# A change to a kernel

A Trainium2 kernel in Tile for eight cores. Each change is traced through the code before it is run; then its result is given, and at the end why.

## The inputs

From the reference program:

~~~python
D_MODEL = 1024
BATCH = 1
SEQ = 512
DEPTH = 1
HEAD_DIM = 64
N_MIX_HEADS = D_MODEL // HEAD_DIM
HEADS_PER_MIXER = N_MIX_HEADS // 4
GROUP_WIDTH = HEADS_PER_MIXER * HEAD_DIM
Q_BLOCK = 128
MOBA_BLOCK = 256
MOBA_TOPK = 3
MLA_Q_RANK = D_MODEL // 4
MLA_KV_RANK = D_MODEL // 8
MLA_NOPE = HEAD_DIM
MLA_ROPE = HEAD_DIM // 2
MLA_V = HEAD_DIM
ROPE_THETA = 10000.0
DILATED_BRANCHES = ((128, 1), (512, 4), (2048, 16))
SWA_WINDOW = 128
SWA_KV_HEADS = 2
SWA_KV_WIDTH = SWA_KV_HEADS * HEAD_DIM
D_FF = 4 * D_MODEL
EPS = 1e-6
NEG = -1e30
COL_WIDTHS = (GROUP_WIDTH, GROUP_WIDTH, GROUP_WIDTH,
              MLA_Q_RANK, MLA_KV_RANK, MLA_ROPE,
              GROUP_WIDTH, GROUP_WIDTH, GROUP_WIDTH,
              GROUP_WIDTH, SWA_KV_WIDTH, SWA_KV_WIDTH)
IN_COLS = sum(COL_WIDTHS)
kernel_name = "hybrid_parallel_moba_mla_dilated_swa"
_drawn_inputs = setup_float32
def setup_float32(seed: int = 0) -> dict:
    key = jax.random.key(0)
    ks = jax.random.split(key, 24)
    f = jnp.float32
    H = HEADS_PER_MIXER
    w = lambda k, shape, fan_in: jax.random.normal(k, shape, f) * (fan_in ** -0.5)
    g = lambda k, shape: 1.0 + 0.02 * jax.random.normal(k, shape, f)
    return {
        "x": jax.random.normal(ks[0], (BATCH, SEQ, D_MODEL), f),
        "attn_norm_g": g(ks[1], (DEPTH, D_MODEL)),
        "w_in": w(ks[2], (DEPTH, D_MODEL, IN_COLS), D_MODEL),
        "moba_q_g": g(ks[3], (DEPTH, HEAD_DIM)),
        "moba_k_g": g(ks[4], (DEPTH, HEAD_DIM)),
        "mla_qlat_g": g(ks[5], (DEPTH, MLA_Q_RANK)),
        "mla_kvlat_g": g(ks[6], (DEPTH, MLA_KV_RANK)),
        "mla_w_uq": w(ks[7], (DEPTH, MLA_Q_RANK, H * (MLA_NOPE + MLA_ROPE)), MLA_Q_RANK),
        "mla_w_ukv": w(ks[8], (DEPTH, MLA_KV_RANK, H * (MLA_NOPE + MLA_V)), MLA_KV_RANK),
        "mla_q_g": g(ks[9], (DEPTH, MLA_NOPE + MLA_ROPE)),
        "mla_k_g": g(ks[10], (DEPTH, MLA_NOPE + MLA_ROPE)),
        "dil_q_g": g(ks[11], (DEPTH, HEAD_DIM)),
        "dil_k_g": g(ks[12], (DEPTH, HEAD_DIM)),
        "swa_q_g": g(ks[13], (DEPTH, HEAD_DIM)),
        "swa_k_g": g(ks[14], (DEPTH, HEAD_DIM)),
        "swa_sinks": 0.5 * jax.random.normal(ks[15], (DEPTH, H), f),
        "group_out_g": g(ks[16], (DEPTH, 4, GROUP_WIDTH)),
        "w_o": w(ks[17], (DEPTH, D_MODEL, D_MODEL), D_MODEL),
        "mlp_norm_g": g(ks[18], (DEPTH, D_MODEL)),
        "w_up": w(ks[19], (DEPTH, D_MODEL, D_FF), D_MODEL),
        "w_down": w(ks[20], (DEPTH, D_FF, D_MODEL), D_FF),
    }
def setup_float32(seed=0):
    import zlib
    import numpy as np
    out = dict(_drawn_inputs(seed))
    spreads = {}
    factors = {'moba_q_g': 8.0,
     'moba_k_g': 8.0,
     'mla_qlat_g': 7.415,
     'mla_kvlat_g': 4.609,
     'mla_q_g': 6.94,
     'mla_k_g': 7.186,
     'dil_q_g': 8.0,
     'dil_k_g': 8.0,
     'swa_q_g': 8.0,
     'swa_k_g': 8.0,
     'swa_sinks': 8.0,
     'group_out_g': 3.773,
     'mlp_norm_g': 3.826}
    for name, (base, spread) in spreads.items():
        noise = np.random.default_rng([zlib.crc32(name.encode()), seed]).standard_normal(out[name].shape)
        drawn = base * np.exp(spread * noise) if base else spread * noise
        out[name] = __import__('jax').numpy.asarray(drawn.astype(out[name].dtype))
    for name, factor in factors.items():
        out[name] = (out[name] * factor).astype(out[name].dtype)
    return out
def setup_inputs():
    return {k: jnp.asarray(v).astype(jnp.bfloat16) for k, v in setup_float32(0).items()}
~~~

## The kernel

This version passes the check below. Lines that stand in the diff are not repeated here, as marked.

~~~python
import numpy as np
import ml_dtypes
from contextlib import ExitStack
from concourse import mybir, bass
BF = mybir.dt.bfloat16
F16 = mybir.dt.float16
F32 = mybir.dt.float32
I32 = mybir.dt.int32
ACT = mybir.ActivationFunctionType
ALU = mybir.AluOpType
AXL = mybir.AxisListType
G8 = [list(range(8))]
EPS = 1e-6
NEG = -1e30
bf16 = ml_dtypes.bfloat16
def input_shard_spec():
    ab = ("core_a", "core_b")
    al = ("core_a", "core_b", "hbm")
    return {
        "mla_w_uq": (None, None, ab),
        "mla_w_ukv": (None, None, ab),
        "swa_sinks": (None, ab),
        "w_up": (None, None, al),
        "w_down": (None, al, None),
    }
def _consts():
    idx = np.arange(1, 13, dtype=np.float32).reshape(4, 3)
    slopes = np.exp2(-8.0 * idx / 12).astype(np.float32)
    i = np.arange(128)
    pos = np.arange(512).astype(np.float32)
    q, k = i[:, None], i[None, :]
    tri = np.where(k <= q, 0.0, NEG)
    prev = np.where(k > q, 0.0, NEG)
    dil = np.zeros((128, 512))
    for d in range(4):
        rel = q - k + d * 128
        c = ((rel <= 128) * 1 + (rel % 4 == 0) * 1 + (rel % 16 == 0) * 1) * (rel >= 0)
        dil[:, (3 - d) * 128:(4 - d) * 128] = np.where(c > 0, np.log(np.maximum(c, 1)), NEG)
    inv = 1.0 / (10000.0 ** (np.arange(0, 32, 2, dtype=np.float32) / 32))
    ang = pos[None, :] * inv[:, None]
# ... lines 41 to 47 stand in the diff
            for j in range(3):
# ... lines 49 to 55 stand in the diff
    for t in range(4):
        sel[p, t, t * 16 + p % 16] = 1
    dup = np.zeros((128, 128))
    for r in range(64):
        dup[64 + r, r % 32] = dup[64 + r, 32 + r % 32] = 1
    am = np.concatenate([prev, tri, dup[:, 0:64]], 1)
# ... lines 62 to 72 stand in the diff
    with ExitStack() as st_:
        st_.enter_context(tc.manual_schedule())
        sb = st_.enter_context(tc.sbuf_pool(name="sb", bufs=1))
        wk = st_.enter_context(tc.sbuf_pool(name="wk", bufs=2))
        ps = st_.enter_context(tc.psum_pool(name="ps", bufs=1))
        dma = nc.sync.dma_start
        pdma = nc.gpsimd.dma_start
        identt = sb.tile([128, 128], BF, name="ident")
        nc.scalar.dma_start(out=identt[:], in_=id_d[:, :])
        ident = identt[:]
        xb = sb.tile([128, 4, 1024], BF, name="xb")
        nc.scalar.dma_start(out=xb[:, 0, :], in_=x[0:128, :])
        grA = sb.tile([8, 128], BF, name="grA")
        nc.scalar.dma_start(out=grA[:], in_=ins["attn_norm_g"][0].rearrange("(k p) -> k p", p=128))
# ... lines 87 to 93 stand in the diff
        for m, nm in enumerate(("moba", "dil", "swa")):
            pdma(out=grR[m:m + 1, 0:64], in_=ins[nm + "_q_g"][:, :])
            pdma(out=grR[m:m + 1, 64:128], in_=ins[nm + "_k_g"][:, :])
        pdma(out=grM[0:1, 0:96], in_=ins["mla_q_g"][:, :])
        pdma(out=grM[1:2, 0:96], in_=ins["mla_k_g"][:, :])
        pdma(out=grL[0:8, :], in_=ins["mlp_norm_g"][0].rearrange("(k p) -> k p", p=128))
        gog = ins["group_out_g"][0].rearrange("(m2 bb) (h d) -> m2 bb h d", m2=2, h=4)
        for m2 in range(2):
            for bb in range(2):
                pdma(out=grL[8 + bb * 4:12 + bb * 4, m2 * 64:(m2 + 1) * 64], in_=gog[m2, bb])
        ones = sb.tile([128, 128], BF, name="ones")
        nc.vector.memset(ones[:], 1.0)
        ones = ones[:]
        warm = sb.tile([128, 512], BF, name="warm")
        nc.vector.memset(warm[:], 1.0)
        pid = nc.partition_id()
        h = pid // 2
        b = pid % 2
        xo = sb.tile([64, 1024], BF, name="xo")
        dma(out=xo[:], in_=x.rearrange("(t r a) c -> r t a c", t=4, r=8)[bass.ds(pid, 1)][0])
        wl = sb.tile([128, 8, 448], BF, name="wl")
        for kk in range(2):
            dma(out=wl[:, kk * 4:kk * 4 + 4, 0:416], in_=w_in[:, kk * 4:kk * 4 + 4, 768:1184])
        for i in range(1, 4):
            dma(out=xb[:, i, :], in_=x[i * 128:(i + 1) * 128, :])
        nc.scalar.preload_act_table_set("natural_log_exp_and_others")
        epsc = sb.tile([128, 1], F32, name="epsc")
        nc.vector.memset(epsc[:], EPS)
        bd64 = sb.tile([128, 128], BF, name="bd64")
        nc.vector.memset(bd64[:], 0.0)
        nc.vector.memset(bd64[0:64, 0:64], 1 / 64)
        nc.vector.memset(bd64[64:128, 64:128], 1 / 64)
# ... lines 126 to 137 stand in the diff
            for r, k in rows:
                nc.tensor.transpose(pg_[:, o:o + k], r, ident[0:k, 0:k])
                o += k
            nc.vector.tensor_copy(dst, pg_[:, 0:n])
        def dummies(n):
            pw = ps.tile([128, 512], F32, name="pw", tag="st", bufs=1)
            for _ in range(n):
# ... lines 145 to 164 stand in the diff
        soq = soi[:].bitcast(F32)[:, :, 64:66]
        wo = sb.tile([128, 2, 4, 1024], BF, name="wo")
        wu = sb.tile([128, 8, 512], BF, name="wu")
        wd = sb.tile([128, 4, 1024], BF, name="wd")
        gls = sb.tile([128, 384], BF, name="gls")
        def late_loads():
            dma(out=gls[:], in_=gl_d[:, :])
            wod = ins["w_o"][0].rearrange("(m2 bb h d) c -> m2 bb d h c", m2=2, bb=2, h=4)
            for bb in range(2):
                for m2 in range(2):
                    dma(out=wo[m2 * 64:(m2 + 1) * 64, bb], in_=wod[m2, bb])
            dma(out=wu[:], in_=ins["w_up"][0].rearrange("(k p) c -> p k c", p=128))
            dma(out=wd[:], in_=ins["w_down"][0].rearrange("(k p) c -> p k c", p=128))
        def rsq(dst, src, bias=None):
            ln = wk.tile([128, 512], F32, name="ln")
            if bias is None:
                nc.scalar.activation(ln[:], src, ACT.Ln)
# ... lines 182 to 188 stand in the diff
            yield
# ... lines 190 to 229 stand in the diff
            for j in range(nb):
                nc.tensor.transpose(pt[:, j, :], P[:, j * 128:(j + 1) * 128], ident)
# ... lines 232 to 239 stand in the diff
            for j in range(nb):
# ... lines 241 to 246 stand in the diff
        def pipeline(units):
            live = []
            units = list(units)
            while units or live:
                if units:
                    live.insert(0, units.pop(0))
                for u in list(live):
                    if next(u, "end") == "end":
                        live.remove(u)
        def role_a():
            wq = sb.tile([128, 8, 128], BF, name="wqA")
            dma(out=wq[:, :, 0:64], in_=w_in[:, :, bass.ds(h * 64 + 1952, 64)])
            dma(out=wq[:, :, 64:128], in_=w_in[:, :, bass.ds((h // 2) * 64 + 2208, 64)])
            wv = sb.tile([128, 8, 64], BF, name="wvA")
            dma(out=wv[:], in_=w_in[:, :, bass.ds((h // 2) * 64 + 2336, 64)])
            wukv = sb.tile([128, 128], BF, name="wukv")
            dma(out=wukv[:], in_=ins["mla_w_ukv"][0])
            wuq = sb.tile([128, 2, 128], BF, name="wuq")
            dma(out=wuq[:, :, 0:96], in_=ins["mla_w_uq"][0].rearrange("(k p) c -> p k c", p=128))
            am = sb.tile([128, 320], BF, name="am")
            dma(out=am[:], in_=am_d[:, :])
# ... lines 268 to 277 stand in the diff
            nc.gpsimd.tensor_copy(wuq[:, :, 112:128], wuq[:, :, 64:80])
            gr = sb.tile([128, 5], F32, name="gr")
            gains(gr[:], 5, (grM[:], 2), (grR[:], 3))
            gs = sb.tile([128, 2], F32, name="gsA")
            nc.gpsimd.tensor_scalar(gs[0:64, 1:2], gr[0:64, 4:5], 0.125, None, ALU.mult)
            nc.gpsimd.tensor_scalar(gs[:, 0:1], gr[:, 0:1], float(96 ** -0.5), None, ALU.mult)
# ... lines 284 to 343 stand in the diff
            bm = sb.tile([128, 640], BF, name="bm")
# ... lines 345 to 396 stand in the diff
            lno = sb.tile([64, 1], F32, name="lno")
# ... lines 398 to 446 stand in the diff
                role_b()
            identf = sb.tile([128, 128], F32, name="identf")
            nc.gpsimd.tensor_copy(identf[:], ident)
            gsumf = sb.tile([128, 128], F32, name="gsumf")
            nc.gpsimd.tensor_copy(gsumf[:], gls[:, 0:128])
# ... lines 452 to 457 stand in the diff
            nc.vector.tensor_copy(sq1[:].rearrange("p (t m) -> p t m", t=4), r1i[:].bitcast(F32)[:, :, 64:66])
            pg = ps.tile([128, 8], F32, name="pg", tag="st", bufs=1)
            nc.tensor.matmul(pg[:], gsumf[:], sq1[:], start=True, stop=True)
            lg = sb.tile([128, 8], F32, name="lg")
            nc.scalar.activation(lg[:], pg[:], ACT.Ln, bias=epsc[:], scale=1.0 / 256)
            rg = sb.tile([128, 8], F32, name="rg")
            nc.scalar.activation(rg[:], lg[:], ACT.Exp, scale=-0.5)
            dg = sb.tile([128, 8, 128], BF, name="dg")
            pot = ps.tile([128, 4, 128], F32, name="pot", tag="mm", bufs=3)
            for j in range(8):
                t, m2 = j // 2, j % 2
                if j % 4 == 3:
                    nc.scalar.activation(dg[:, j, :], ident, ACT.Copy, scale=rg[:, j:j + 1])
                else:
                    (nc.gpsimd if j % 4 == 2 else nc.vector).tensor_scalar(dg[:, j, :], ident, rg[:, j:j + 1], None, ALU.mult)
                nc.tensor.matmul(pot[m2 * 64:(m2 + 1) * 64, t, :], r1[:, t, m2 * 64:(m2 + 1) * 64], dg[:, j, :], start=True, stop=True)
            oT = sb.tile([128, 2, 4, 64], BF, name="oT")
            for bb in range(2):
                nc.vector.tensor_tensor(
                    oT[:, bb].rearrange("p h (t a) -> p t h a", t=4),
                    pot[:].rearrange("p t (h b a) -> p b t h a", h=4, b=2)[:, 1 - bb],
                    gl[:, 8 + bb * 4:12 + bb * 4].unsqueeze(1).unsqueeze(3).to_broadcast([128, 4, 4, 16]), ALU.mult)
            py = ps.tile([128, 8, 64], F32, name="py", tag="mm", bufs=3)
            xmT = sb.tile([128, 8, 64], F32, name="xmT")
            xs = [sb.tile([128, 4, 64], BF, name="xs%d" % j) for j in range(2)]
            for j in range(2):
                for f in range(j * 4, j * 4 + 4):
                    for bb in range(2):
                        for hh in range(4):
                            nc.tensor.matmul(py[:, f, :], wo[:, bb, hh, f * 128:(f + 1) * 128], oT[:, bb, hh], start=(bb + hh == 0), stop=(bb + hh == 4))
                fs = slice(j * 4, j * 4 + 4)
                nc.vector.tensor_tensor(xmT[:, fs, :], py[:, fs, :], xoT[:, fs, :], ALU.add)
                nc.vector.tensor_tensor(xs[j][:], xmT[:, fs, :], gl[:, j * 4:j * 4 + 4].unsqueeze(2).to_broadcast([128, 4, 64]), ALU.mult)
                inc = cc.remote_dma_broadcast_einops(ev[j][:].rearrange("p r k c -> p r (k c)"), xs[j][:].rearrange("p k c -> p (k c)"), remote_sem=S_[1 + j], repeat="R p f -> S p R f")
                cc.wait_inc(S_[1 + j], inc, acquire=[ev[j][:]])
            uT = sb.tile([128, 4, 512], BF, name="uT")
            tags = (("mm", 3), ("mm", 3), ("o", 2), ("o", 2))
            pus = [ps.tile([128, 512], F32, name="pu%d" % f, tag=tags[f][0], bufs=tags[f][1]) for f in range(4)]
            for kk in range(2):
                for f in range(4):
                    for k in range(kk * 4, kk * 4 + 4):
                        nc.tensor.matmul(pus[f][:].rearrange("p (r c) -> p r c", r=8), wu[:, k, f * 128:(f + 1) * 128], ev[k // 4][:, :, k % 4, :], start=(k == 0), stop=(k == 7))
            for f in range(4):
                ur = wk.tile([128, 512], BF, name="ur")
                nc.scalar.activation(ur[:].rearrange("p (t r a) -> p t r a", t=4, r=8), pus[f][:].rearrange("p (r t a) -> p t r a", r=8, t=4), ACT.Relu)
                nc.vector.tensor_tensor(uT[:, f, :], ur[:], ur[:], ALU.mult)
            sqx = sb.tile([128, 8, 64], BF, name="sqx")
            nc.scalar.activation(sqx[:].rearrange("p k c -> p (k c)"), xmT[:].rearrange("p k c -> p (k c)"), ACT.Square)
            pss = ps.tile([64, 1], F32, name="pss", tag="st", bufs=1)
            for k in range(8):
                nc.tensor.matmul(pss[:], sqx[:, k, :], ones[:, 0:1], start=(k == 0), stop=(k == 7))
            r2 = sb.tile([64, 1], F32, name="r2")
            nc.vector.tensor_scalar(r2[:], pss[:], 1.0 / 1024, EPS, ALU.mult, ALU.add)
            nc.vector.reciprocal(r2[:], r2[:])
            xm = sb.tile([64, 2, 512], F32, name="xm")
            for j in range(2):
                pxm = ps.tile([64, 4, 128], F32, name="pxm", tag="tp", bufs=2)
                for k in range(4):
                    nc.tensor.transpose(pxm[:, k, :], xmT[:, j * 4 + k, :], identf[:])
                nc.scalar.activation(xm[:, j, :], pxm[:].rearrange("p k c -> p (k c)"), ACT.Copy)
            pf = [ps.tile([64, 512], F32, name="pf%d" % j, tag="o", bufs=2) for j in range(2)]
            for t in range(4):
                part = wk.tile([128, 1024], BF, name="part", bufs=4)
                for hf in range(2):
                    pd = ps.tile([128, 512], F32, name="pd", tag="mm", bufs=3)
                    for f in range(4):
                        nc.tensor.matmul(pd[:], uT[:, f, t * 128:(t + 1) * 128], wd[:, f, hf * 512:(hf + 1) * 512], start=(f == 0), stop=(f == 3))
                    if hf == 0:
                        nc.vector.tensor_copy(part[:, 0:512], pd[:])
                    else:
                        nc.scalar.activation(part[:, 512:1024], pd[:], ACT.Copy)
                inc = cc.remote_dma_broadcast_einops(r3[t][:], part[:], remote_sem=S_[3 + t], rearrange="R (S a) c -> S (R a) c")
                cc.wait_inc(S_[3 + t], inc, acquire=[r3[t][:]])
            for t in range(4):
                for hf in range(2):
                    nc.tensor.matmul(pf[hf][:], sel[:, t, :], r3[t][:, hf * 512:(hf + 1) * 512], start=(t == 0), stop=(t == 3))
            fo = sb.tile([64, 1024], BF, name="fo")
            for hf in range(2):
                nc.vector.scalar_tensor_tensor(fo[:, hf * 512:(hf + 1) * 512], pf[hf][:], r2[:], xm[:, hf, :], ALU.mult, ALU.add)
            inc = cc.remote_dma_broadcast_einops(fa[:], fo[:], remote_sem=S_[7], repeat="R (t a) c -> S (R a) t c", sizes={"t": 4})
            cc.wait_inc(S_[7], inc, acquire=[fa[:]])
            for t in range(4):
                dma(out=out[t * 128:(t + 1) * 128, :], in_=fa[:, t, :])
~~~

## The check

Each version is built for the chip and then run in the instruction-level simulator with its race detector on. The run must end, and the outputs must be finite and agree with the reference within bounds. A version can fail by a data race, a semaphore race, a deadlock, NaN or inf, wrong values, a read of memory that it has not written, or a refusal by the build. The simulator fills memory that was never written with NaN and refuses most reads of bytes that still belong to an earlier tile. Tile gives a tile its slot at its first write; tiles of one tag take their slots in the order in which the code first writes them, while other ready work may be reordered; a deadlock over slots is found when the kernel is built. The race detector takes semaphore waits and drains, with what follows from them, as order. Queue order serves between TensorE's matmuls and transposes, except in the row-tile case below; on another engine it does not order a compute instruction's write after an earlier compute instruction's read, whatever the distance. It also counts as data races, when nothing orders them, two engines on one PSUM bank and 32-partition quadrant, reads included; two matmuls from different row tiles of one tiling mode into one bank and quadrant; and two Pool instructions in which different Q7 cores both read or both write the same 16 partitions, the cores being counted from each operand's start partition. A wait on an engine's compute instruction covers its earlier compute instructions. Most reads of SBUF or PSUM bytes last written under another tensor's name are refused, padding included.

## Change 1, to the kernel above

~~~diff
--- before.py
+++ after.py
@@ -41,7 +41,8 @@
     c, s = np.cos(ang), np.sin(ang)
     cs = np.concatenate([c, c, -s, s], 0).astype(np.float32)
     al = np.zeros((4, 9, 512), np.float32)
-    sl = np.zeros((4, 128, 4), np.float32)
+    ks = np.zeros((4, 6, 513), np.float32)
+    qs = np.ones((4, 6, 512), np.float32)
     for h in range(4):
         for m in range(3):
             v = (slopes[h, m] * pos).astype(np.float32)
@@ -49,7 +50,8 @@
                 hi = v.astype(np.float16).astype(np.float32)
                 al[h, m * 3 + j] = hi
                 v = v - hi
-        sl[h] = (slopes[h, 2] * pos).reshape(4, 128).T
+        ks[h, 0:3, 0:512] = qs[h, 3:6] = al[h, 6:9]
+        ks[h, 3:6, 512] = 1
     p = np.arange(128)
     g = (p[:, None] % 32 == p[None, :] % 32) * 1.0
     sel = np.zeros((128, 4, 64))
@@ -62,11 +64,11 @@
     bm = np.concatenate([tri, dil], 1)
     gl = np.concatenate([g, sel.reshape(128, 256)], 1)
     return (np.eye(128).astype(bf16), am.astype(bf16), bm.astype(bf16), gl.astype(bf16),
-            cs, al.astype(np.float16), sl)
+            cs, al[:, 0:6].astype(np.float16), ks.astype(np.float16), qs.astype(np.float16))
 def kernel(tc, ins, outs):
     nc = tc.nc
     out = outs[0][0]
-    id_d, am_d, bm_d, gl_d, cs_d, al_d, sl_d = [
+    id_d, am_d, bm_d, gl_d, cs_d, al_d, ks_d, qs_d = [
         nc.inline_tensor(a, name="kc%d" % i) for i, a in enumerate(_consts())]
     x = ins["x"][0]
     w_in = ins["w_in"][0].rearrange("(k p) c -> p k c", p=128)
@@ -87,7 +89,7 @@
         grK = sb.tile([3, 128], BF, name="grK")
         grR = sb.tile([3, 128], BF, name="grR")
         grM = sb.tile([2, 128], BF, name="grM")
-        sk = sb.tile([128, 1], BF, name="sk")
+        sk = sb.tile([65, 1], BF, name="sk")
         grL = sb.tile([16, 128], BF, name="grL")
         pdma(out=grK[0:1, :], in_=ins["mla_kvlat_g"][:, :])
         pdma(out=grK[1:3, :], in_=ins["mla_qlat_g"][0].rearrange("(k p) -> k p", p=128))
@@ -126,12 +128,14 @@
         ones96 = sb.tile([128, 128], BF, name="ones96")
         nc.vector.memset(ones96[:], 0.0)
         nc.vector.memset(ones96[0:96], 1.0)
-        latS = sb.tile([128, 4, 64], F16, name="latS")
-        nc.vector.memset(latS[0:64, 3, :], 0.0)
-        kT = [sb.tile([67, 512], F16, name="kT%d" % m) for m in range(2)]
-        qT = [sb.tile([67, 512], F16, name="qT%d" % m) for m in range(2)]
+        latSi = sb.tile([128, 4, 32], I32, name="latS")
+        latS = latSi[:].bitcast(F16)
+        nc.vector.memset(latSi[0:64, 3, :], 0)
+        kT = [sb.tile([70, 513], F16, name="kT%d" % m) for m in range(2)]
+        qT = [sb.tile([70, 512], F16, name="qT%d" % m) for m in range(2)]
         for m in range(2):
             nc.vector.memset(qT[m][64:67], 1.0)
+        nc.vector.memset(kT[0][0:64, 512:513], 0.0)
         def gains(dst, n, *rows):
             pg_ = ps.tile([128, 16], BF, name="pgf", tag="st", bufs=1)
             o = 0
@@ -145,20 +149,25 @@
                 nc.tensor.matmul(pw[:], ones, warm[:], start=True, stop=True)
         ga = sb.tile([128, 8], F32, name="ga")
         xg = sb.tile([128, 8, 4, 128], F16, name="xg")
-        ssx = sb.tile([128, 4], F32, name="ssx")
-        ee = sb.tile([128, 4], F32, name="ee")
-        lnx = sb.tile([128, 4], F32, name="lnx")
         rx = sb.tile([128, 4], F32, name="rx")
-        dE = sb.tile([128, 4, 128], BF, name="dE")
-        dE2 = dE[:].rearrange("p b c -> p (b c)")
+        def row_stats():
+            lt = latAi[:].bitcast(BF)
+            prx = ps.tile([128, 4], F32, name="prx", tag="st", bufs=1)
+            d3 = sb.tile([3, 512], BF, name="d3")
+            nc.gpsimd.tensor_copy(d3[:].rearrange("p (t r a) -> p t r a", t=4, r=8), lt[0:3, :, 3, :].rearrange("p r (t a) -> p t r a", t=4))
+            for i in range(4):
+                nc.tensor.matmul(prx[:, i:i + 1], d3[:, i * 128:(i + 1) * 128], ones[0:3, 0:1], start=True, stop=True)
+            lnx = sb.tile([128, 4], F32, name="lnx")
+            nc.scalar.activation(lnx[:], prx[:], ACT.Ln)
+            nc.scalar.activation(rx[:], lnx[:], ACT.Exp, scale=-0.5)
+            return d3
+        e3 = sb.tile([3, 128], BF, name="e3")
+        nc.vector.memset(e3[:], EPS)
         def x_T(i):
             tp = ps.tile([128, 8, 128], BF, name="tp", tag="tp", bufs=2)
             for k in range(8):
                 nc.tensor.transpose(tp[:, k, :], xb[:, i, k * 128:(k + 1) * 128], ident)
             nc.vector.tensor_tensor(xg[:, :, i, :], tp[:], ga[:].unsqueeze(2).to_broadcast([128, 8, 128]), ALU.mult)
-        def x_sq(i):
-            junk = wk.tile([128, 1024], BF, name="junk")
-            nc.scalar.activation(junk[:], xb[:, i, :], ACT.Square, accum_out=ssx[:, i:i + 1])
         xk = lambda k: xg[:, k].rearrange("p b c -> p (b c)")
         soi = sb.tile([128, 4, 66], I32, name="soi")
         so = soi[:].bitcast(BF)
@@ -182,7 +191,7 @@
             else:
                 nc.scalar.activation(ln[:], src, ACT.Ln, bias=bias)
             nc.scalar.activation(dst, ln[:], ACT.Exp, scale=-0.5)
-        def qk_pass(w, gq, gk, qT, kT):
+        def qk_pass(w, gq, gk, qT, kT, d3):
             pqk = ps.tile([128, 512], F32, name="pqk", tag="mm", bufs=3)
             for k in range(8):
                 nc.tensor.matmul(pqk[:], w[:, k, :], xk(k), start=(k == 0), stop=(k == 7))
@@ -190,40 +199,42 @@
             sqm = wk.tile([128, 512], BF, name="sq", tag="sq", bufs=3)
             nc.scalar.activation(sqm[:], pqk[:], ACT.Square)
             st = ps.tile([128, 512], F32, name="st", tag="st", bufs=1)
-            nc.tensor.matmul(st[:], ones, dE2, start=True, stop=False)
+            nc.tensor.matmul(st[:], e3[:], d3[:], start=True, stop=False)
             nc.tensor.matmul(st[:], bd64[:], sqm[:], start=False, stop=True)
             ri = wk.tile([128, 512], F32, name="rinv", tag="rinv")
             rsq(ri[:], st[:])
-            nc.vector.scalar_tensor_tensor(kT[0:64], pqk[64:128], gk, ri[64:128], ALU.mult, ALU.mult)
+            nc.vector.scalar_tensor_tensor(kT[0:64, 0:512], pqk[64:128], gk, ri[64:128], ALU.mult, ALU.mult)
             nc.vector.scalar_tensor_tensor(qT[0:64], pqk[0:64], gq, ri[0:64], ALU.mult, ALU.mult)
             yield
-        def v_rows(vt, wv, i):
-            pv = ps.tile([128, 64], F32, name="pv", tag="o", bufs=2)
-            for k in range(8):
-                nc.tensor.matmul(pv[:], xg[:, k, i, :], wv(k), start=(k == 0), stop=(k == 7))
-            nc.scalar.activation(vt, pv[:], ACT.Copy, scale=rx[:, i:i + 1])
-        def unit(m, t, qT, kT, vt, lo, mask, sink=None):
+        def v_rows(vt, wv):
+            pv = ps.tile([128, 4, 64], F32, name="pv", tag="o", bufs=2)
+            for i in range(4):
+                for k in range(8):
+                    nc.tensor.matmul(pv[:, i, :], xg[:, k, i, :], wv(k), start=(k == 0), stop=(k == 7))
+            nc.vector.tensor_tensor(vt, pv[:], rx[:].unsqueeze(2).to_broadcast([128, 4, 64]), ALU.mult)
+        def unit(m, t, qT, kT, vt, lo, mask, sink=False, rq=None):
             n = (t + 1 - lo) * 128
+            e = n + sink
             S = ps.tile([128, 512], F32, name="S", tag="mm", bufs=3)
             qs = qT[:, t * 128:(t + 1) * 128]
-            if mask.shape[-1] < n:
-                d = n - mask.shape[-1]
+            d = max(n - mask.shape[-1], 0)
+            if d:
                 nc.tensor.matmul(S[:, 0:d], qs, kT[:, lo * 128:lo * 128 + d], start=True, stop=True)
-            else:
-                d = 0
             nc.tensor.matmul(S[:, d:n], qs, kT[:, lo * 128 + d:(t + 1) * 128], start=True, stop=False)
             nc.tensor.matmul(S[:, d:n], ident, mask[:, mask.shape[-1] - (n - d):], start=False, stop=True)
+            if sink:
+                nc.tensor.matmul(S[:, n:e], qs, kT[:, 512:513], start=True, stop=True)
             yield
             nm = wk.tile([128, 1], F32, name="nm", bufs=4)
-            nc.vector.tensor_reduce(nm[:], S[:, 0:n], AXL.X, ALU.max, negate=True)
-            if sink is not None:
-                nc.vector.tensor_tensor(nm[:], nm[:], sink[1][:, t:t + 1], ALU.min)
+            nc.vector.tensor_reduce(nm[:], S[:, 0:e], AXL.X, ALU.max, negate=True)
+            if rq is not None:
+                nc.vector.tensor_tensor(nm[:], nm[:], rq[:, t:t + 1], ALU.mult)
             P = wk.tile([128, 512], BF, name="P", bufs=3)
             l = wk.tile([128, 1], F32, name="l", bufs=4)
-            nc.scalar.activation(P[:, 0:n], S[:, 0:n], ACT.Exp, bias=nm[:], accum_out=l[:])
-            if sink is not None:
-                es = wk.tile([128, 1], F32, name="es", bufs=4)
-                nc.scalar.activation(es[:], nm[:], ACT.Exp, bias=sink[0][:, t:t + 1])
+            if rq is not None:
+                nc.scalar.activation(P[:, 0:e], S[:, 0:e], ACT.Exp, bias=nm[:], scale=rq[:, t:t + 1], accum_out=l[:])
+            else:
+                nc.scalar.activation(P[:, 0:e], S[:, 0:e], ACT.Exp, bias=nm[:], accum_out=l[:])
             yield
             pt = ps.tile([128, 4, 128], BF, name="pt", tag="tp", bufs=2)
             nb = n // 128
@@ -232,8 +243,6 @@
             PT = wk.tile([128, 4, 128], BF, name="PT", bufs=3)
             nc.vector.tensor_copy(PT[:, 0:nb, :], pt[:, 0:nb, :])
             rl = wk.tile([128, 1], F32, name="rl", bufs=4)
-            if sink is not None:
-                nc.vector.tensor_tensor(l[:], l[:], es[:], ALU.add)
             nc.vector.reciprocal(rl[:], l[:])
             yield
             po = ps.tile([128, 64], F32, name="po", tag="o", bufs=2)
@@ -241,6 +250,7 @@
                 nc.tensor.matmul(po[:], PT[:, j, :], vt(lo + j), start=(j == 0), stop=(j == nb - 1))
             ov = so[:, t, m * 64:(m + 1) * 64]
             nc.scalar.activation(ov, po[:], ACT.Copy, scale=rl[:])
+            yield
             j2 = wk.tile([128, 64], BF, name="j2")
             nc.vector.scalar_tensor_tensor(j2[:], ov, 1.0, ov, ALU.mult, ALU.mult, accum_out=soq[:, t, m:m + 1])
             yield
@@ -268,10 +278,9 @@
             tri, prevtri, dup = am[:, 128:256], am[:, 0:256], am[:, 256:320]
             cs = sb.tile([128, 512], F32, name="cs")
             dma(out=cs[64:128], in_=cs_d[:, :])
-            dma(out=kT[0][64:67, :], in_=al_d[bass.ds(h, 1)][0][6:9, :])
-            sinkc = sb.tile([128, 4], F32, name="sinkc")
-            dma(out=sinkc[:], in_=sl_d[bass.ds(h, 1)][0])
-            dma(out=sk[:], in_=ins["swa_sinks"][0:1, :].to_broadcast([128, 1]))
+            dma(out=kT[0][64:70, :], in_=ks_d[bass.ds(h, 1)][0])
+            dma(out=qT[0][64:70, :], in_=qs_d[bass.ds(h, 1)][0])
+            dma(out=sk[64:65, :], in_=ins["swa_sinks"][0:1, :])
             nc.gpsimd.tensor_copy(grM[:, 96:112], grM[:, 80:96])
             nc.gpsimd.tensor_copy(grM[:, 112:128], grM[:, 64:80])
             nc.gpsimd.tensor_copy(wuq[:, :, 96:112], wuq[:, :, 80:96])
@@ -284,60 +293,57 @@
             gk1 = sb.tile([128, 1], F32, name="gk1")
             nc.gpsimd.memset(gk1[64:128], 1.0)
             nc.gpsimd.tensor_copy(gk1[0:64], gr[0:64, 1:2])
-            skf = sb.tile([128, 4], F32, name="skf")
-            nc.gpsimd.tensor_scalar(skf[:], sinkc[:], sk[:, 0:1], None, ALU.add)
-            nsk = sb.tile([128, 4], F32, name="nsk")
-            nc.gpsimd.tensor_scalar(nsk[:], skf[:], -1.0, None, ALU.mult)
+            nc.gpsimd.tensor_copy(kT[0][64:65, 512:513], sk[64:65, :])
             csg = sb.tile([128, 512], F32, name="csg")
             nc.vector.tensor_scalar(csg[64:128], cs[64:128], gr[64:128, 1:2], None, ALU.mult)
             lat = lambda c, lo=0, hi=128: latA[lo:hi, :, c, :].rearrange("p r (t a) -> p t r a", t=4)
             o4 = lambda ap: ap.rearrange("p (t r a) -> p t r a", t=4, r=8)
             kvn = sb.tile([128, 512], F16, name="kvn")
-            nc.gpsimd.tensor_copy(o4(kvn[:]), lat(0))
-            gate()
-            late_loads()
-            krc = sb.tile([128, 512], F16, name="krc")
-            nc.vector.tensor_tensor(o4(krc[64:128]), lat(3, 64), o4(csg[64:128]), ALU.mult)
-            sqk = wk.tile([128, 512], BF, name="sq", tag="sq", bufs=3)
-            nc.scalar.activation(o4(sqk[64:96]), lat(3, 64, 96), ACT.Square, scale=float(96 ** -0.5))
             pn = ps.tile([128, 512], F32, name="pn", tag="mm", bufs=3)
             nc.tensor.matmul(o4(pn[0:64, :]), wukv[:, 0:64], lat(0), start=True, stop=True)
             pq = ps.tile([128, 512], F32, name="pq", tag="mm", bufs=3)
             for j in range(2):
                 nc.tensor.matmul(o4(pq[:]), wuq[:, j, :], lat(1 + j), start=(j == 0), stop=(j == 1))
+            sqk = wk.tile([128, 512], BF, name="sq", tag="sq", bufs=3)
+            nc.scalar.activation(o4(sqk[64:96]), lat(3, 64, 96), ACT.Square, scale=float(96 ** -0.5))
             nc.scalar.activation(sqk[0:64], pn[0:64], ACT.Square, scale=float(96 ** -0.5))
+            krc = sb.tile([128, 512], F16, name="krc")
+            nc.vector.tensor_tensor(o4(krc[64:128]), lat(3, 64), o4(csg[64:128]), ALU.mult)
+            d3 = row_stats()
+            nc.gpsimd.tensor_copy(o4(kvn[:]), lat(0))
+            gate()
+            late_loads()
             sqq = wk.tile([128, 512], BF, name="sq", tag="sq", bufs=3)
             nc.scalar.activation(sqq[:], pq[:], ACT.Square, scale=float(96 ** -0.5))
-            qk = qk_pass(wq, gs[0:64, 1:2], gr[64:128, 4:5], qT[0], kT[0])
-            next(qk)
-            nc.tensor.matmul(pn[64:128, :], dup[64:128, :], krc[64:128], start=True, stop=True)
+            qTm = sb.tile([128, 512], F16, name="qTm")
+            nc.vector.scalar_tensor_tensor(qTm[64:128], pq[64:128], gs[64:128, 0:1], cs[64:128], ALU.mult, ALU.mult)
+            nc.vector.tensor_scalar(qTm[0:64], pq[0:64], gs[0:64, 0:1], None, ALU.mult)
             st = ps.tile([128, 512], F32, name="st", tag="st", bufs=1)
             nc.tensor.matmul(st[:], ones96[0:96], sqk[0:96], start=True, stop=True)
+            nc.tensor.matmul(pn[64:128, :], dup[64:128, :], krc[64:128], start=True, stop=True)
+            qk = qk_pass(wq, gs[0:64, 1:2], gr[64:128, 4:5], qT[0], kT[0], d3)
+            next(qk)
             rk = wk.tile([128, 512], F32, name="rinv", tag="rinv")
             rsq(rk[:], st[:], bias=epsc[:])
             kTm = sb.tile([128, 512], F16, name="kTm")
             nc.vector.scalar_tensor_tensor(kTm[:], pn[:], gk1[:], rk[:], ALU.mult, ALU.mult)
-            st = ps.tile([128, 512], F32, name="st", tag="st", bufs=1)
-            nc.tensor.matmul(st[:], ones96[:], sqq[:], start=True, stop=True)
+            prq = ps.tile([128, 4], F32, name="prq", tag="o", bufs=2)
+            for i in range(4):
+                nc.tensor.matmul(prq[:, i:i + 1], sqq[:, i * 128:(i + 1) * 128], ones96[:, 0:1], start=True, stop=True)
+            lnq = sb.tile([128, 4], F32, name="lnq")
+            nc.scalar.activation(lnq[:], prq[:], ACT.Ln, bias=epsc[:])
+            rq = sb.tile([128, 4], F32, name="rq")
+            nc.scalar.activation(rq[:], lnq[:], ACT.Exp, scale=-0.5)
             pvm = ps.tile([128, 4, 64], F32, name="pvm", tag="o", bufs=2)
             for i in range(4):
                 nc.tensor.matmul(pvm[:, i, :], kvn[:, i * 128:(i + 1) * 128], wukv[:, 64:128], start=True, stop=True)
             vm = sb.tile([128, 4, 64], BF, name="vm")
             nc.vector.tensor_copy(vm[:], pvm[:])
-            rq = wk.tile([128, 512], F32, name="rinv", tag="rinv")
-            rsq(rq[:], st[:], bias=epsc[:])
-            qTm = sb.tile([128, 512], F16, name="qTm")
-            uqr = sb.tile([128, 512], F32, name="uqr")
-            nc.vector.scalar_tensor_tensor(uqr[64:128], pq[64:128], gs[64:128, 0:1], rq[64:128], ALU.mult, ALU.mult)
-            nc.vector.tensor_tensor(qTm[64:128], uqr[64:128], cs[64:128], ALU.mult)
-            nc.vector.scalar_tensor_tensor(qTm[0:64], pq[0:64], gs[0:64, 0:1], rq[0:64], ALU.mult, ALU.mult)
             next(qk)
             vt = sb.tile([128, 4, 64], BF, name="vtA")
-            def fill(i):
-                v_rows(vt[:, i], lambda k: wv[:, k], i)
-                yield
-            pipeline([x_ for t in range(4) for x_ in (unit(0, t, qTm, kTm, lambda j: vm[:, j, :], 0, tri), fill(t))]
-                     + [unit(1, t, qT[0], kT[0], lambda j: vt[:, j, :], max(t - 1, 0), prevtri, (skf, nsk)) for t in range(4)])
+            v_rows(vt[:], lambda k: wv[:, k])
+            pipeline([unit(0, t, qTm, kTm, lambda j: vm[:, j, :], 0, tri, rq=rq) for t in range(4)]
+                     + [unit(1, t, qT[0], kT[0], lambda j: vt[:, j, :], max(t - 1, 0), prevtri, sink=True) for t in range(4)])
         def role_b():
             wq = [sb.tile([128, 8, 128], BF, name="wqB%d" % m) for m in range(2)]
             wv = sb.tile([128, 8, 2, 64], BF, name="wvB")
@@ -345,52 +351,45 @@
             for m, o in enumerate((0, 1184)):
                 dma(out=wq[m][:, :, 0:64], in_=w_in[:, :, bass.ds(h * 64 + o, 64)])
                 dma(out=wq[m][:, :, 64:128], in_=w_in[:, :, bass.ds(h * 64 + o + 256, 64)])
-                dma(out=kT[m][64:67, :], in_=al_d[bass.ds(h, 1)][0][m * 3:m * 3 + 3, :])
+                dma(out=kT[m][64:67, 0:512], in_=al_d[bass.ds(h, 1)][0][m * 3:m * 3 + 3, :])
                 dma(out=wv[:, :, m, :], in_=w_in[:, :, bass.ds(h * 64 + o + 512, 64)])
                 if m == 0:
                     dma(out=bm[:], in_=bm_d[:, :])
-            gate()
-            late_loads()
             gr = sb.tile([128, 3], F32, name="grB")
             gains(gr[:], 3, (grR[:], 3))
             gs = sb.tile([64, 2], F32, name="gsB")
             nc.gpsimd.tensor_scalar(gs[:], gr[0:64, 0:2], 0.125, None, ALU.mult)
-            vt = sb.tile([128, 4, 2, 64], BF, name="vtB")
-            qk = [qk_pass(wq[m], gs[:, m:m + 1], gr[64:128, m:m + 1], qT[m], kT[m]) for m in range(2)]
+            d3 = row_stats()
+            vt = sb.tile([128, 2, 4, 64], BF, name="vtB")
+            qk = [qk_pass(wq[m], gs[:, m:m + 1], gr[64:128, m:m + 1], qT[m][0:67], kT[m][0:67, 0:512], d3) for m in range(2)]
             next(qk[0])
             next(qk[0])
-            for i in range(4):
-                v_rows(vt[:, i, 0, :], lambda k: wv[:, k, 0, :], i)
+            gate()
+            late_loads()
+            v_rows(vt[:, 0], lambda k: wv[:, k, 0, :])
             next(qk[1])
             next(qk[1])
-            def fill(i):
-                v_rows(vt[:, i, 1, :], lambda k: wv[:, k, 1, :], i)
-                yield
-            pipeline([x_ for t in range(4) for x_ in (unit(0, t, qT[0], kT[0], lambda j: vt[:, j, 0, :], 0, bm[:, 0:128]), fill(t))]
-                     + [unit(1, t, qT[1], kT[1], lambda j: vt[:, j, 1, :], 0, bm[:, 128:640]) for t in range(4)])
+            v_rows(vt[:, 1], lambda k: wv[:, k, 1, :])
+            pipeline([unit(m, t, qT[m][0:67], kT[m][0:67, 0:512], lambda j, m=m: vt[:, m, j, :], 0, bm[:, 0:128] if m == 0 else bm[:, 128:640])
+                      for m in range(2) for t in range(4)])
         def gate():
             nc.gpsimd.tensor_copy(wo[0:1, 0, 0, 0:1], latA[0:1, 0, 0, 0:1])
         r1i = sb.tile([128, 4, 66], I32, name="r1i")
         r1 = r1i[:].bitcast(BF)
-        latA = sb.tile([128, 8, 4, 64], F16, name="latA")
+        latAi = sb.tile([128, 8, 4, 32], I32, name="latA")
+        latA = latAi[:].bitcast(F16)
         ev = [sb.tile([128, 8, 4, 64], BF, name="ev%d" % j) for j in range(2)]
         r3 = [sb.tile([128, 1024], BF, name="r3_%d" % t) for t in range(4)]
         fa = sb.tile([128, 4, 1024], BF, name="fa")
-        with tc.collective(replica_groups=G8, shared_outs=[latA[:], r1i[:], ev[0][:], ev[1][:], fa[:]] + [r[:] for r in r3], sems=9) as cc:
+        with tc.collective(replica_groups=G8, shared_outs=[latAi[:], r1i[:], ev[0][:], ev[1][:], fa[:]] + [r[:] for r in r3], sems=9) as cc:
             S_ = list(cc.sems)
-            dummies(8)
+            dummies(4)
             gains(ga[:], 8, (grA[:], 8))
-            x_T(0)
-            x_sq(0)
             pxo = ps.tile([128, 8, 64], BF, name="pxo", tag="tp", bufs=2)
             for k in range(8):
                 nc.tensor.transpose(pxo[:, k, :], xo[:, k * 128:(k + 1) * 128], ident[0:64, 0:64])
             xgo = sb.tile([128, 8, 64], F16, name="xgo")
             nc.vector.tensor_tensor(xgo[:], pxo[:], ga[:].unsqueeze(2).to_broadcast([128, 8, 64]), ALU.mult)
-            for kk in range(2):
-                ks = slice(kk * 4, kk * 4 + 4)
-                nc.vector.tensor_copy(wl[:, ks, 416:432], wl[:, ks, 400:416])
-                nc.vector.tensor_copy(wl[:, ks, 432:448], wl[:, ks, 384:400])
             junk = wk.tile([128, 1024], BF, name="junk")
             sso = sb.tile([64, 1], F32, name="sso")
             nc.scalar.activation(junk[0:64], xo[:], ACT.Square, accum_out=sso[:])
@@ -398,49 +397,55 @@
             nc.scalar.activation(lno[:], sso[:], ACT.Ln, bias=epsc[0:64], scale=1.0 / 1024)
             rxo = sb.tile([64, 3], F32, name="rxo")
             nc.scalar.activation(rxo[:, 2:3], lno[:], ACT.Exp, scale=-0.5)
+            ms = sb.tile([64, 2], F32, name="ms")
+            m3 = sb.tile([64, 3], BF, name="m3")
+            nc.gpsimd.tensor_scalar(ms[:, 0:1], sso[:], 1.0 / 1024, EPS, ALU.mult, ALU.add)
+            for j in range(3):
+                nc.gpsimd.tensor_copy(m3[:, j:j + 1], ms[:, 0:1])
+                if j < 2:
+                    nc.gpsimd.tensor_copy(ms[:, 1:2], m3[:, j:j + 1])
+                    nc.gpsimd.tensor_tensor(ms[:, 0:1], ms[:, 0:1], ms[:, 1:2], ALU.subtract)
+            cpw = lambda kk: [nc.vector.tensor_copy(wl[:, kk * 4:kk * 4 + 4, o:o + 16], wl[:, kk * 4:kk * 4 + 4, i:i + 16]) for o, i in ((416, 400), (432, 384))]
+            x_T(0)
+            cpw(0)
             nc.vector.tensor_scalar(rxo[:, 0:1], rxo[:, 2:3], float(128 ** -0.5), None, ALU.mult)
             nc.vector.tensor_scalar(rxo[:, 1:2], rxo[:, 2:3], float(256 ** -0.5), None, ALU.mult)
             dl = sb.tile([64, 3, 64], F16, name="dl")
             nc.vector.tensor_scalar(dl[:, 2, :], ident[0:64, 0:64], rxo[:, 2:3], None, ALU.mult)
             glt = sb.tile([128, 3], F32, name="glt")
             gains(glt[:], 3, (grK[:], 3))
+            cpw(1)
+            dummies(2)
             plat = ps.tile([64, 448], F32, name="plat", tag="mm", bufs=3)
             for k in range(8):
                 nc.tensor.matmul(plat[:], xgo[:, k, :], wl[:, k, :], start=(k == 0), stop=(k == 7))
+            latr = sb.tile([64, 448], F16, name="latr")
+            nc.vector.tensor_copy(latr[:], plat[:])
             ssl = sb.tile([64, 2], F32, name="ssl")
             jl = sb.tile([64, 256], BF, name="jl")
-            nc.scalar.activation(jl[:, 0:128], plat[:, 256:384], ACT.Square, scale=rxo[:, 0:1], accum_out=ssl[:, 0:1])
-            nc.scalar.activation(jl[:], plat[:, 0:256], ACT.Square, scale=rxo[:, 1:2], accum_out=ssl[:, 1:2])
-            latr = sb.tile([64, 448], F16, name="latr")
-            nc.vector.tensor_copy(latr[:], plat[:])
+            nc.scalar.activation(jl[:, 0:128], latr[:, 256:384], ACT.Square, scale=rxo[:, 0:1], accum_out=ssl[:, 0:1])
+            nc.scalar.activation(jl[:], latr[:, 0:256], ACT.Square, scale=rxo[:, 1:2], accum_out=ssl[:, 1:2])
             lnl = sb.tile([64, 2], F32, name="lnl")
             nc.scalar.activation(lnl[:], ssl[:], ACT.Ln, bias=epsc[0:64])
             rl_ = sb.tile([64, 2], F32, name="rl_")
             nc.scalar.activation(rl_[:], lnl[:], ACT.Exp, scale=-0.5)
-            xoT = sb.tile([128, 8, 64], BF, name="xoT")
-            nc.vector.tensor_copy(xoT[:], pxo[:])
+            plt = ps.tile([128, 4, 64], F32, name="plt", tag="o", bufs=2)
+            nc.tensor.matmul(plt[0:3, 3, :], m3[:], ident[0:64, 0:64], start=True, stop=True)
+            nc.tensor.matmul(plt[64:128, 3, :], latr[:, 384:448], dl[:, 2, :], start=True, stop=True)
+            x_T(1)
+            dummies(3)
             for j in range(2):
                 nc.vector.tensor_scalar(dl[:, j, :], ident[0:64, 0:64], rl_[:, j:j + 1], rxo[:, 2:3], ALU.mult, ALU.mult)
-            x_sq(1)
-            dummies(4)
-            plt = ps.tile([128, 4, 64], F32, name="plt", tag="o", bufs=2)
-            nc.tensor.matmul(plt[64:128, 3, :], latr[:, 384:448], dl[:, 2, :], start=True, stop=True)
             nc.tensor.matmul(plt[:, 0, :], latr[:, 256:384], dl[:, 0, :], start=True, stop=True)
             for j in range(2):
                 nc.tensor.matmul(plt[:, 1 + j, :], latr[:, j * 128:(j + 1) * 128], dl[:, 1, :], start=True, stop=True)
-            nc.vector.tensor_copy(latS[64:128, 3, :], plt[64:128, 3, :])
+            nc.scalar.activation(latSi[:].bitcast(BF)[0:3, 3, :], plt[0:3, 3, :], ACT.Copy)
+            nc.scalar.activation(latS[64:128, 3, :], plt[64:128, 3, :], ACT.Copy)
             nc.vector.tensor_tensor(latS[:, 0:3, :], plt[:, 0:3, :], glt[:].unsqueeze(2).to_broadcast([128, 3, 64]), ALU.mult)
-            inc = cc.remote_dma_broadcast_einops(latA[:].rearrange("p r k c -> p r (k c)"), latS[:].rearrange("p k c -> p (k c)"), remote_sem=S_[8], repeat="R p f -> S p R f")
-            cc.wait_inc(S_[8], inc, acquire=[latA[:]])
-            x_T(1)
+            inc = cc.remote_dma_broadcast_einops(latAi[:].rearrange("p r k c -> p r (k c)"), latSi[:].rearrange("p k c -> p (k c)"), remote_sem=S_[8], repeat="R p f -> S p R f")
+            cc.wait_inc(S_[8], inc, acquire=[latAi[:]])
             for i in (2, 3):
                 x_T(i)
-                x_sq(i)
-            nc.scalar.activation(lnx[:], ssx[:], ACT.Ln, bias=epsc[:], scale=1.0 / 1024)
-            nc.scalar.activation(rx[:], lnx[:], ACT.Exp, scale=-0.5)
-            nc.gpsimd.tensor_scalar(ee[:], ssx[:], EPS / 1024, EPS * EPS, ALU.mult, ALU.add)
-            for i in range(4):
-                nc.gpsimd.tensor_scalar(dE[:, i, :], ident, ee[:, i:i + 1], None, ALU.mult)
             with tc.If(b == 0) as cmp:
                 role_a()
             with cmp.Else():
@@ -452,6 +457,11 @@
             gl = sb.tile([128, 16], F32, name="gl")
             gains(gl[:], 16, (grL[:], 16))
             sel = gls[:, 128:384].rearrange("p (t c) -> p t c", t=4)
+            pxo = ps.tile([128, 8, 64], BF, name="pxo", tag="tp", bufs=2)
+            for k in range(8):
+                nc.tensor.transpose(pxo[:, k, :], xo[:, k * 128:(k + 1) * 128], ident[0:64, 0:64])
+            xoT = sb.tile([128, 8, 64], BF, name="xoT")
+            nc.vector.tensor_copy(xoT[:], pxo[:])
             inc = cc.remote_dma_broadcast_einops(r1i[:], soi[:], remote_sem=S_[0], rearrange="R (S a) t f -> S (R a) t f")
             cc.wait_inc(S_[0], inc, acquire=[r1i[:]])
             sq1 = sb.tile([128, 8], F32, name="sq1")
~~~

### Trace

1. Hunks in order.
- `_consts`: `sl` goes. `ks` is (4,6,513), `qs` is (4,6,512), and `al` is cut to 6 rows.
- Top tiles: `sk` [65,1]; `latSi` I32 with an F16 view; `kT` [70,513]; `qT` [70,512]; a memset of `kT[0][0:64, 512:513]`.
- `row_stats` (PSUM tag st) and `e3` replace `x_sq`, `ee` and `dE`.
- `qk_pass` takes `d3`. `v_rows` fills one [128,4,64] tile of tag o.
- `unit` gets a sink column, `rq` and one more yield.
- role_a is reordered and gains `prq`; role_b moves its gate.
- The latency part adds `m3`, writes `plt[0:3,3,:]`, and shares `latAi`. The `xoT` copy moves after the roles.

2. Does the I32 `latSi` cover the old bytes? [128,4,32]×4 B equals [128,4,64]×2 B. Slot 3, rows 0-63, is zeroed by the memset; rows 0-2 are then written through `bitcast(BF)[0:3, 3, :]`, rows 64-127 by the F16 copy, and slots 0-2 by the DVE multiply. Every byte sent has been written. `latA` and the BF view in `row_stats` are bitcasts of `latAi`, the tensor named in `acquire=[latAi[:]]`, so both views follow the remote wait.

3. The `m3` values: `ms` = sso/1024 + EPS. Trip 0 rounds it to bf16 and subtracts; trip 1 does the same; trip 2 only stores. All Pool operands start at partition 0, so each core keeps its own partitions. `plt[0:3,3,:]` has K=64, M=3, N=64 and gives out[j,n]=m3[n,j]; the bf16 copy of a bf16 value is exact.

4. Does the `plt` bank lose data? The order is rows 0-2 of columns 192-255, then rows 64-127 of them, then columns 0-191, each a lone start=True matmul. The Trainium skill's PSUM page says first_mm clears bits over the bank and leaves data, and nothing accumulates here. All start at row 0 with K=64. ACT and DVE reads of the bank lie in one tile, whose bank accesses the dependency tracking serializes.

5. `row_stats`: `lt[0:3, :, 3, :]` is [3,8,64]. Source core r, element t*16+a goes to t*128+r*16+a, which agrees with `xo`'s "(t r a)" order. `prx[:, i]` sums the three parts, giving mean square + EPS, so Ln needs no bias. The old value was ssx/1024 with the same EPS bias: equal. The tag st order in role_a is pgf, prx, st, then qk_pass's st; each has its reader (Ln, `rsq`) issued before the next one's first write. qk_pass yields after the pqk matmuls, so its st comes only at the second `next(qk)`, after `rsq(rk...)`. No slot cycle.

6. The `st` group: `e3`×`d3` gives EPS·(ms+EPS), the old `ee`, with EPS rounded to bf16. The K=3 matmul uses rows at 0 and the K=128 one uses the whole array, both on one bank. Is this a row-tile conflict? The check names different row tiles of one tiling mode; here the modes differ and both start at row 0, so queue order serves. This is the least familiar access.

7. Sink column. `ks` column 512 has 0 in rows 0-2 and 1 in rows 3-5. Row 64 of `kT[0]` there becomes sk by the Pool copy, after the DMA it overlaps. `qs` is 1 in rows 0-2 and slope·pos in rows 3-5. The product is sk + slope·pos_q, which is the old `skf`; for columns 0-511, rows 67-69 of kT are 0, so scores keep slope·pos_k. Is every K row written? Rows 0-63 of column 512 by the DVE memset, 0-511 by qk_pass, 64-69 by the two DMAs. `sk` is read only at partition 64, where its DMA wrote.

8. The Pool copy at partition 64 runs on core 0, counted from its start, while whole-tile Pool ops use core 4 there. Do they share bytes? No other Pool instruction touches `sk` or that kT element, so they share no bytes; but the check's rule is on the same 16 partitions, so such a pair still needs an order.

9. `unit` with sink: t=0 gives n=128, e=129; t=3 gives lo=2, n=256, e=257. The mask is 256 wide, so d=0. The sink's start=True comes after the scores' stop and clears bits only. The max runs over e columns and `accum_out` adds the sink's exponential; the transposes read only n columns. The removed `es` and its add are thus accounted for.

10. `rq`: `qTm` is left unnormalized and S is scaled in Exp, with nm = -max·rq. rq is positive, so the maximum is preserved; NEG scaled by rq stays finite and exponentiates to 0. `prq[:, i]` sums sqq's first 96 rows through `ones96`, giving row-wise sums in block t. The rotary part is linear in the scale, so the factor moves freely. F16 holds values of the order of the gain 7.4.

11. Slots in role_a: mm holds pn, pq and pqk, three of three; pq is freed by `qTm` and `sqq`, pn by `kTm`, pqk at the second `next(qk)`, all issued before any S. Tag o passes prq, pvm, pv and po, each evacuated soon. In `pipeline` a tick issues S of unit n, Exp of n-1, transposes of n-2, po of n-3 and j2 of n-4; P (3), l (4) and rl (4) cover those distances.

12. `v_rows`: four eight-step groups run one after another in 1 KiB of a bank. Each start clears bits of finished groups only. `rx` is written in each branch by `row_stats` before either v_rows.

13. role_b slices `kT[m][0:67, 0:512]` and `qT[m][0:67]`; row 64-66 writes come from the memset and `al_d`, whose six rows satisfy m*3+3 ≤ 6. The gate still precedes `late_loads`, and no earlier role_b instruction reads wo, wu, wd or gls.

14. Moved `xoT`: the first pxo frees at `xgo`; the second is transposed from the intact `xo` after the roles, and `xoT` is written before `py` is added. `ssl` now squares `latr` from SBUF, after its copy: only an F16 rounding. SBUF changes by a few KiB at most, with uqr and dE removed.

15. No fault is found. The riskiest access is the K=3 then K=128 accumulation into `st`, closed by `nc.tensor.matmul(st[:], bd64[:], sqm[:], start=False, stop=True)` following on the same queue from row 0. The forecast is that the version passes, with some doubt left for that mixed-size group and for builder rules not shown.

Verdict before the run: it passes the check (chance of passing: 79 in 100).

### Result

The version passed the check.

## Why change 1 passed

A near version read memory that it had not written, or went out of bounds:

~~~text
concourse.bass_interp.WorkerFailure: Worker process crashed during simulation: 1 (exit code 1), 3 (exit code 1), 5 (exit code 1), 7 (exit code 1)
Worker 1 raised RuntimeError: Attempt to read data for sbuf tensor kT0_162 (id: 22) accessed memory that's partially uninitialized
(The other workers' errors are in this exception's `raised`, and on stderr.)
~~~

From that version to this one:

~~~diff
--- before.py
+++ after.py
@@ -136,4 +136,5 @@
         for m in range(2):
             nc.vector.memset(qT[m][64:67], 1.0)
+        nc.vector.memset(kT[0][0:64, 512:513], 0.0)
         def gains(dst, n, *rows):
             pg_ = ps.tile([128, 16], BF, name="pgf", tag="st", bufs=1)
~~~

The sink column of `kT[0]` could most easily have broken. In role_a, `unit` with `sink=True` issues `nc.tensor.matmul(S[:, n:e], qs, kT[:, 512:513], start=True, stop=True)`, which takes all 70 rows of column 512 into the contraction.

`qk_pass` fills rows 0-63 only in `kT[0:64, 0:512]`. The `ks_d` DMA writes rows 64-69, and the Pool copy then puts the sink into row 64. Rows 0-63 of column 512 have one writer, `nc.vector.memset(kT[0][0:64, 512:513], 0.0)`. Its zeros also keep the q features out of the sink logit, leaving `sk` plus slope times position.

The near version differs by that line alone. Its message says a read of `kT0_162` met partially uninitialized memory. No instruction is named, but this matmul is the only one in the code that reads column 512, the only column whose writers differ. It lists workers 1, 3, 5 and 7, while the code gives role_a to `b == 0`. How workers map to `pid` is not printed, but role_b slices `kT[m][0:67, 0:512]` and never reads column 512.

The deciding rule comes from the check and the message: every element an input operand of a matmul spans must have been written, even one meant to contribute nothing.

The trace in hindsight. Step 7 decided it. It listed the writers of column 512 row by row, rows 0-63 "by the DVE memset", and the near version's run confirms that this writer is needed. The recounts hold: n=128, e=129 at t=0; n=256, e=257 at t=3; 1 KiB for `pv`. 

Step 15 put the greatest risk in the K=3 then K=128 group on `st`; the pass settles that doubt for the checker, not for a chip. Step 11's "each evacuated soon" for tag o was asserted rather than traced; the build's success settles it.

To carry over. When a matmul operand gains a column, list for every contraction row of that column the instruction that writes it before the read, including rows meant to add zero and rows whose usual writer stops at the old width.
